# A change to a kernel

A Trainium2 kernel in Tile. Each change is traced through the code before it is run; then its result is given, and at the end why.

## The inputs

From the reference program:

~~~python
D_MODEL = 1024
BATCH = 1
SEQ = 2048
DEPTH = 1
CTX_LEN = 256
GRID_W = 64
EPS = 1e-6
MIX_WIDTH = D_MODEL
GLA_WIDTH = MIX_WIDTH // 2
DIFF_WIDTH = MIX_WIDTH - GLA_WIDTH
GLA_HEADS = 4
GLA_DV = GLA_WIDTH // GLA_HEADS
GLA_DK = GLA_DV // 2
GLA_QK = GLA_HEADS * GLA_DK
GLA_GATE_RANK = 16
GLA_GATE_NORM = 16.0
GLA_CHUNK = 64
DIFF_HEADS = 4
DIFF_DV = DIFF_WIDTH // DIFF_HEADS
DIFF_DH = DIFF_DV // 2
ROPE_BASE = 10000.0
ROPE_AXIS_DIM = DIFF_DH // 2
Q_BLOCK = 128
FFN_HIDDEN = ((8 * D_MODEL // 3 + 255) // 256) * 256
IN_SIZES = (GLA_QK, GLA_QK, GLA_WIDTH, GLA_WIDTH, 2 * GLA_GATE_RANK, DIFF_WIDTH, DIFF_WIDTH, DIFF_WIDTH)
W_IN_COLS = sum(IN_SIZES)
kernel_name = "hymba_gla_diffattn_dit_block"
_drawn_inputs = setup_inputs
def setup_inputs(seed: int = 0) -> dict:
    key = jax.random.key(seed)
    ks = jax.random.split(key, 20)
    f32 = jnp.float32
    nrm = lambda k, shape, s: jax.random.normal(k, shape, f32) * s
    return {
        "x": nrm(ks[0], (BATCH, SEQ, D_MODEL), 1.0),
        "c": nrm(ks[1], (BATCH, D_MODEL), 1.0),
        "ctx": nrm(ks[2], (BATCH, CTX_LEN, D_MODEL), 1.0),
        "c_ctx": nrm(ks[3], (D_MODEL,), 1.0),
        "w_mod": nrm(ks[4], (DEPTH, D_MODEL, 6 * D_MODEL), 0.5 * D_MODEL ** -0.5),
        "b_mod": nrm(ks[5], (DEPTH, 6 * D_MODEL), 0.01),
        "norm1_g": 1.0 + nrm(ks[6], (DEPTH, D_MODEL), 0.02),
        "w_in": nrm(ks[7], (DEPTH, D_MODEL, W_IN_COLS), D_MODEL ** -0.5),
        "gla_gate_up": nrm(ks[8], (DEPTH, 2, GLA_GATE_RANK, GLA_QK), GLA_GATE_RANK ** -0.5),
        "gla_gate_bias": nrm(ks[9], (DEPTH, 2, GLA_QK), 0.1),
        "gla_norm_g": 1.0 + nrm(ks[10], (DEPTH, GLA_DV), 0.02),
        "diff_q_norm_g": 1.0 + nrm(ks[11], (DEPTH, DIFF_DH), 0.02),
        "diff_k_norm_g": 1.0 + nrm(ks[12], (DEPTH, DIFF_DH), 0.02),
        "diff_lambda_q": nrm(ks[13], (DEPTH, 2, DIFF_DH), 0.1),
        "diff_lambda_k": nrm(ks[14], (DEPTH, 2, DIFF_DH), 0.1),
        "diff_norm_g": 1.0 + nrm(ks[15], (DEPTH, DIFF_DV), 0.02),
        "w_out": nrm(ks[16], (DEPTH, MIX_WIDTH, D_MODEL), MIX_WIDTH ** -0.5),
        "norm2_g": 1.0 + nrm(ks[17], (DEPTH, D_MODEL), 0.02),
        "w_ffn_in": nrm(ks[18], (DEPTH, D_MODEL, 2 * FFN_HIDDEN), D_MODEL ** -0.5),
        "w_ffn_out": nrm(ks[19], (DEPTH, FFN_HIDDEN, D_MODEL), FFN_HIDDEN ** -0.5),
    }
def setup_inputs(seed=0):
    import zlib
    import numpy as np
    out = dict(_drawn_inputs(seed))
    spreads = {}
    factors = {'ctx': 4.672,
     'b_mod': 4.206,
     'norm1_g': 8.0,
     'gla_gate_bias': 8.0,
     'gla_norm_g': 8.0,
     'diff_q_norm_g': 8.0,
     'diff_k_norm_g': 8.0,
     'diff_lambda_q': 8.0,
     'diff_lambda_k': 8.0,
     'diff_norm_g': 8.0,
     'norm2_g': 8.0}
    for name, (base, spread) in spreads.items():
        noise = np.random.default_rng([zlib.crc32(name.encode()), seed]).standard_normal(out[name].shape)
        drawn = base * np.exp(spread * noise) if base else spread * noise
        out[name] = __import__('jax').numpy.asarray(drawn.astype(out[name].dtype))
    for name, factor in factors.items():
        out[name] = (out[name] * factor).astype(out[name].dtype)
    return out
~~~

## The kernel

This version passes the check below. Parts that the changes do not touch are left out, as marked.

~~~python
import math
from contextlib import ExitStack
import numpy as np
import concourse.bass as bass
import concourse.tile as tile
from concourse import mybir
from concourse.masks import make_identity
from concourse._compat import with_exitstack
F32 = mybir.dt.float32
F32R = mybir.dt.float32r
AF = mybir.ActivationFunctionType
ALU = mybir.AluOpType
AX = mybir.AxisListType
PSUM = bass.MemoryType.PSUM
DRAM = bass.MemoryType.DRAM
P = 128
D = 1024
KT = 8
SEQ = 2048
CTX = 256
NK = SEQ + CTX
NG = NK // 256
NT = SEQ // P
HID = 2816
NH = HID // P
EPS = 1e-6
LAM_INIT = 0.8 - 0.6 * math.exp(-0.3 * 0)
GCOLS = 1568
# ... lines 29 to 41 stand in the diff
WPOOL = (0,)
VF = tuple(t for t in range(NK // P) if t % 6 in VFP)
VH = tuple(t for t in range(NK // P) if t not in VF)
LEVELS = (1, 2, 4, 8, 16, 32, 64)
@with_exitstack
def dit_block(ctx: ExitStack, tc: tile.TileContext, x, c, cx, c_ctx, w_mod, b_mod, norm1_g, w_in, gate_up,
              gate_bias, gla_g, qn_g, kn_g, lam_q, lam_k, diff_g, w_out, norm2_g, w_fi, w_fo,
              cosf, sinf, lmask, out, dbg=None):
    nc = tc.nc
    V, S, T, G = nc.vector, nc.scalar, nc.tensor, nc.gpsimd
    ST, LR, SR = nc.sync, nc.sync, nc.sync
    load = nc.sync.dma_start
# ... lines 54 to 59 left out
    dram = ctx.enter_context(tc.tile_pool(name="dram", bufs=1, space=DRAM))
# ... lines 61 to 66 left out
    def mul(o, a, b, eng=None):
        (eng or V).tensor_tensor(out=o, in0=a, in1=b, op=ALU.mult)
    def add(o, a, b, eng=None):
        (eng or V).tensor_tensor(out=o, in0=a, in1=b, op=ALU.add)
    def sub(o, a, b, eng=None):
        (eng or V).tensor_tensor(out=o, in0=a, in1=b, op=ALU.subtract)
    def split(hi, lo, src):
        S.activation(hi, src, AF.Copy)
        sub(lo, src, f(hi))
    def mm3(ps, a, b, start, stop, **how):
        T.matmul(ps, a[0], b[0], start=start, stop=False, **how)
        T.matmul(ps, a[0], b[1], start=False, stop=False, **how)
        T.matmul(ps, a[1], b[0], start=False, stop=stop, **how)
# ... lines 80 to 89 left out
    cc = cols[:, 0:16].rearrange("p (s k) -> p k s", k=KT)
    n1g, n2g = cols[:, 16:24], cols[:, 24:32]
    b2col = cols[:, 32:48]
    Tall = ctile("Tall", [P, NT + 2, 4])
# ... lines 94 to 96 left out
    A1 = ctile("A1", [P, 2, KT])
    B1 = ctile("B1", [P, 2, KT])
    A2 = ctile("A2", [P, KT])
    B2 = ctile("B2", [P, KT])
    gw = ctile("gw", [32, 4, 2, 64])
    l0all = ctile("l0all", [P, NT, 4])
    neglam = ctile("neglam", [P, 1])
    glagain = ctile("glagain", [P, P])
    gt_d = [dtile("gt1", [P, D]), dtile("gt2", [P, D])]
    hd = [(dtile(f"hdh{g}", [P, KT, 256], F32R), dtile(f"hdl{g}", [P, KT, 256], F32R)) for g in range(NG)]
    rs_d = [dtile(f"rs{t}", [P, 512]) for t in range(NT)]
    qi_d = [dtile(f"qi{t}", [P, 512]) for t in range(NT)]
    oi_d = [dtile(f"oi{t}", [P, 512]) for t in range(NT)]
    su_d = [(dtile(f"sf{t}", [64, 512]), dtile(f"ub{t}", [64, 512])) for t in range(NT)]
    q_d = [dtile(f"q{u}", [P, 4, SEQ], F32R) for u in "hl"]
    k_d = [dtile(f"k{u}", [P, 4, NK], F32R) for u in "hl"]
    v_d = {"f": dtile("vf", [P, len(VF), 512]), "h": dtile("vh", [P, len(VH), 512], F32R),
           "l": dtile("vl", [P, len(VH), 512], F32R)}
    md_d = [[dtile(f"md{h}_{t}", [P, P]) for t in range(NT)] for h in range(4)]
    x1_d = [dtile(f"x1_{t}", [P, D]) for t in range(NT)]
    h2_d = [[dtile(f"h2_{k}{b}", [P, 4, 512]) for b in range(2)] for k in range(2)]
    act_d = [[dtile(f"act{h}{b}", [P, 4, NH, P]) for b in range(2)] for h in range(2)]
    def rms_rstd(pool, ss, n, width, nm):
        sd = pool.tile([P, width], F32, name=nm + "_sd", tag=nm + "_sd")
        S.activation(sd, ss, AF.Sqrt, bias=eps_t, scale=1.0 / n)
        rs = pool.tile([P, width], F32, name=nm + "_rs", tag=nm + "_rs")
        V.reciprocal(rs, sd)
        return rs
    def modulated(xin, pool, psp, Ac, Bc, dest, done=None, hb=2):
        xn = []
        for t in range(2):
            n_t = pool.tile([P, D], F32, name="xn", tag="xn")
            ss = pool.tile([P, 1], F32, name="ss", tag="ss")
            S.activation(n_t, xin[t], AF.Square, accum_out=ss)
            rs = rms_rstd(pool, ss, D, 1, "n")
            V.tensor_scalar(out=n_t, in0=xin[t], scalar1=rs, scalar2=None, op0=ALU.mult)
            xn.append(n_t)
        yield
        for kp in range(KT // 2):
            ps = psp.tile([P, 2, 256], F32, name="tp", tag="tp")
            ht = pool.tile([P, 2, 256], F32, name="ht", tag="ht", bufs=hb)
            hi, lo = dest(kp)
            for j in range(2):
                k = 2 * kp + j
                for t in range(2):
                    T.transpose(ps[:, j, t * P:(t + 1) * P], xn[t][:, k * P:(k + 1) * P], ident)
            for j in range(2):
                k = 2 * kp + j
                V.tensor_scalar(out=ht[:, j, :], in0=ps[:, j, :], scalar1=Ac[:, k:k + 1], scalar2=Bc[:, k:k + 1],
                                op0=ALU.mult, op1=ALU.add)
            split(hi, lo, ht)
# ... lines 148 to 150 left out
    with ExitStack() as st:
        wsa = st.enter_context(tc.tile_pool(name="s12a", bufs=1, reuse_waits="tile"))
        hsh = st.enter_context(tc.tile_pool(name="s12h", bufs=2, reuse_waits="tile"))
        wsb = st.enter_context(tc.tile_pool(name="s12b", bufs=1, reuse_waits="tile"))
        st1 = st.enter_context(ExitStack())
        wp = st1.enter_context(tc.tile_pool(name="s1w", bufs=1, reuse_waits="tile"))
        wk = st1.enter_context(tc.tile_pool(name="s1k", bufs=2, reuse_waits="tile"))
        raw = st1.enter_context(tc.tile_pool(name="s1r", bufs=2, reuse_waits="tile"))
        ps_mm = st1.enter_context(tc.tile_pool(name="s1mm", bufs=4, space=PSUM, reuse_waits="tile"))
        ps_tp = st1.enter_context(tc.tile_pool(name="s1tp", bufs=2, space=PSUM, reuse_waits="tile"))
        ps_t4 = st1.enter_context(tc.tile_pool(name="s1t4", bufs=2, space=PSUM, reuse_waits="tile"))
# ... lines 162 to 166 left out
        for t in range(2):
            xt = wk.tile([P, D], F32, name="xt", tag="xt")
            S.dma_start(xt, x[0, (NT - 2 + t) * P:(NT - 1 + t) * P, :])
            xin0.append(xt)
# ... lines 171 to 174 left out
        cch = wp.tile([P, KT, 2], F32R, name="cch")
        ccl = wp.tile([P, KT, 2], F32R, name="ccl")
        split(cch, ccl, cc)
        pmod = [ps_mm.tile([P, 512], F32, name="mm", tag="mm") for _ in range(4)]
        for k in range(KT):
# ... lines 180 to 198 left out
            for j in range(4):
                js = slice(j * 512, (j + 1) * 512)
# ... lines 201 to 205 left out
        V.tensor_scalar(out=dgain, in0=cols[:, 48:49], scalar1=1.0 - LAM_INIT, scalar2=None, op0=ALU.mult)
# ... lines 207 to 246 left out
        V.tensor_reduce(out=le, in_=lq.rearrange("p (z d) -> p z d", d=64), axis=AX.X, op=ALU.add)
        S.activation(le, le, AF.Exp)
        V.scalar_tensor_tensor(out=neglam, in0=le[:, 1:2], scalar=-LAM_INIT, in1=le[:, 0:1], op0=ALU.add, op1=ALU.subtract)
# ... lines 250 to 274 left out
                dst = wk.tile([P, D], F32, name="xt", tag="xt")
# ... lines 276 to 290 left out
        tiles = {}
        def build(g):
            s = 1 if g == 0 else 0
            xin = list(xin0) if g == NG - 1 else []
            for t in range(2 - len(xin)):
                xt = wk.tile([P, D], F32, name="xt", tag="xt")
# ... lines 297 to 313 left out
        def proj(g, t, i):
            hh, hl = tiles[g]
# ... lines 316 to 347 left out
            rs = rms_rstd(wk, ss, 64, 8, "qk")
# ... lines 349 to 386 left out
        for _ in build(NG - 1):
# ... lines 388 to 390 left out
        with tc.manual_schedule(engines={mybir.EngineType.PE}):
# ... lines 392 to 418 left out
        wk = st.enter_context(tc.tile_pool(name="s2k", bufs=2, reuse_waits="tile"))
        gl = st.enter_context(tc.tile_pool(name="s2g", bufs=2, reuse_waits="tile"))
        gz = st.enter_context(tc.tile_pool(name="s2z", bufs=1, reuse_waits="tile"))
        ps_mm = st.enter_context(tc.tile_pool(name="s2mm", bufs=3, space=PSUM, reuse_waits="tile"))
        ps_z = st.enter_context(tc.tile_pool(name="s2zz", bufs=1, space=PSUM, reuse_waits="tile"))
        ps_lv = st.enter_context(tc.tile_pool(name="s2lv", bufs=2, space=PSUM, reuse_waits="tile"))
        ps_gm = st.enter_context(tc.tile_pool(name="s2gm", bufs=2, space=PSUM, reuse_waits="tile"))
# ... lines 426 to 439 left out
        def load_h(g):
            if g < 2:
                hts[g] = tiles[g]
            elif g < NG:
                hh = hsh.tile([P, KT, 256], F32R, name="hh", tag="hh")
                hl = hsh.tile([P, KT, 256], F32R, name="hl", tag="hl")
# ... lines 446 to 467 left out
        def gproj(tt, cols_=(3, 0, 1, 2)):
            g, t = divmod(tt, 2)
            lt = tt - 2
            hh, hl = hts[g]
# ... lines 472 to 508 left out
        def gla_chunk(tt):
# ... lines 510 to 512 left out
            if lat:
# ... lines 514 to 522 left out
                at = gl.tile([P, 4, P], F32, name="at", tag="at")
# ... lines 524 to 581 left out
                S0 = gl.tile([P, 4, P], F32, name="S", tag="S")
# ... lines 583 to 585 left out
                S1 = gl.tile([P, 4, P], F32, name="S", tag="S")
# ... lines 587 to 600 left out
                S1 = gl.tile([P, 4, P], F32, name="S", tag="S")
# ... lines 602 to 612 left out
        with tc.manual_schedule(engines={mybir.EngineType.PE}):
            first, second, late = None, None, []
            for slot in range(2 * NG + 2):
# ... lines 616 to 627 left out
                seq = [q_ for q_ in (first, second) * 6 if q_ is not None]
# ... lines 629 to 631 left out
                seq = iter(seq)
                for u in units:
                    acc_ += u
                    while cnt * step + step / 2 < acc_:
                        q_ = next(seq, None)
# ... lines 637 to 646 left out
                first = gla_chunk(slot) if slot < 2 * NG else None
    marks = []
    with ExitStack() as st:
        sm = st.enter_context(tc.tile_pool(name="s3m", bufs=6, reuse_waits="tile"))
        pa = st.enter_context(tc.tile_pool(name="s3pa", bufs=4, reuse_waits="tile"))
        kv = st.enter_context(tc.tile_pool(name="s3kv", bufs=1, reuse_waits="tile"))
        ap = st.enter_context(tc.tile_pool(name="s3a", bufs=3, reuse_waits="tile"))
        sp = st.enter_context(tc.tile_pool(name="s3s", bufs=2, reuse_waits="tile"))
        qp = st.enter_context(tc.tile_pool(name="s3q", bufs=2, reuse_waits="tile"))
        kp_ = st.enter_context(tc.tile_pool(name="s3k", bufs=3, reuse_waits="tile"))
        pb = st.enter_context(tc.tile_pool(name="s3pb", bufs=PB, reuse_waits="tile"))
        ps_s = st.enter_context(tc.tile_pool(name="s3ps", bufs=NS, space=PSUM, reuse_waits="tile"))
        ps_t = st.enter_context(tc.tile_pool(name="s3pt", bufs=NTB, space=PSUM, reuse_waits="tile"))
        ps_o = st.enter_context(tc.tile_pool(name="s3po", bufs=NO, space=PSUM, reuse_waits="tile"))
# ... lines 661 to 676 left out
        def load_v(h, n):
# ... lines 678 to 680 left out
            for u, m, dt, ld in (("f", nf, F32, load), ("h", nh, F32R, loadr), ("l", nh, F32R, loadr)):
                if m:
                    v.append(kv.tile([P, m, P], dt, name=f"v{u}{n}", tag=f"v{u}{n}"))
# ... lines 684 to 692 left out
        def load_q(h, qb, half):
            qd = [[qp.tile([P, 256], F32R, name=f"q{u}{c_}", tag=f"q{u}{c_}") for c_ in range(2)] for u in "hl"]
            o0 = qb * 512 + half * 256
            for u in range(2):
                for c_ in range(2):
                    for r_ in range(2):
                        loadr(qd[u][c_][r_ * 64:(r_ + 1) * 64, :], q_d[u][c_ * 64:(c_ + 1) * 64, h, o0:o0 + 256])
            qs_[h, qb, half] = qd
        def score_stream():
            later, ring = [], iter(range(64))
            for bi, (h, qb, i0, nq) in enumerate(blocks):
                as_[bi] = []
                for i in range(i0, i0 + nq):
                    qd = qs_[h, qb, i // 2]
                    qc = slice(i % 2 * P, (i % 2 + 1) * P)
                    pr = [(pa if next(ring) % (4 + PB) < 4 else pb).tile([P, NK], F32, name="p0", tag="p0"), sp.tile([P, NK], F32, name="p1", tag="p1")]
                    as_[bi].append(pr[0])
                    ls = []
                    for c_ in range(2):
                        mx = sm.tile([P, 5], F32, name="mx", tag="mx")
                        for j, (o0, n) in enumerate(CH):
                            ps = ps_s.tile([P, 512], F32, name="s", tag="s")
                            T.matmul(ps[:, 0:n], qd[0][c_][:, qc], ks_[h, c_][:, o0:o0 + n], start=True, stop=False)
                            T.matmul(ps[:, 0:n], qd[1][c_][:, qc], ks_[h, c_][:, o0:o0 + n], start=False, stop=True)
                            V.tensor_scalar(out=pr[c_][:, o0:o0 + n], in0=ps[:, 0:n], scalar1=1.0, scalar2=-3.0e38,
                                            op0=ALU.mult, op1=ALU.max, accum_out=mx[:, j:j + 1])
                            if j == len(CH) - 1:
                                nm = sm.tile([P, 1], F32, name="nm", tag="nm")
                                V.tensor_reduce(out=nm, in_=mx, axis=AX.X, op=ALU.max, negate=True)
                                l = l0all[:, qb * 4 + i, h:h + 1] if c_ == 0 else sm.tile([P, 1], F32, name="l1", tag="l1")
                                S.activation(pr[c_], pr[c_], AF.Exp, bias=nm, accum_out=l)
                                ls.append(l)
                                if c_ == 1:
                                    later.append([CD, combine(pr, ls, bi == len(blocks) - 1 and i >= i0 + nq - 2)])
# ... lines 727 to 734 left out
        def combine(pr, ls, last):
            def go():
# ... lines 737 to 739 left out
                V.tensor_scalar(out=cf, in0=ls[0], scalar1=r1, scalar2=neglam, op0=ALU.mult, op1=ALU.mult)
                for e, o0, o1 in CSPLIT:
                    p0, p1 = pr[0][:, o0:o1], pr[1][:, o0:o1]
                    if e == 0 or last:
                        V.scalar_tensor_tensor(out=p0, in0=p1, scalar=cf, in1=p0, op0=ALU.mult, op1=ALU.add)
                    else:
                        V.tensor_scalar(out=p1, in0=p1, scalar1=cf, scalar2=None, op0=ALU.mult)
                        add(p0, p1, p0, G)
            return go
        def av_stream():
            ats, po, ending = {}, None, []
            NB = len(blocks) * NKT
            for p in range(NB + LOOK + 4):
                if p < NB:
# ... lines 754 to 758 left out
                    if kt % 6 in VFP:
                        at = ap.tile([P, 4, P], F32, name="at", tag="at", bufs=LOOK + 2)
                        S.activation(at[:, 0:nq, :], pt[:, 0:nq, :], AF.Copy)
                        ats[p] = (at,)
                    else:
                        ah = ap.tile([P, 4, P], F32R, name="ah", tag="at", bufs=LOOK + 2)
                        al = ap.tile([P, 4, P], F32R, name="al", tag="al", bufs=LOOK + 2)
                        split(ah[:, 0:nq, :], al[:, 0:nq, :], pt[:, 0:nq, :])
# ... lines 767 to 773 left out
                if 0 <= a < NB:
# ... lines 775 to 778 left out
                    at, v = [t_[:, 0:nq, :] for t_ in ats.pop(a)], vs_[h, kt]
                    if kt % 6 in VFP:
                        T.matmul(po[:, 0:nq, :], v[0], at[0], start=kt == 0, stop=kt == NKT - 1)
                    else:
                        mm3(po[:, 0:nq, :], v, at, kt == 0, kt == NKT - 1)
                    if kt == NKT - 1:
                        ot = ap.tile([P, 4, P], F32, name="ot", tag="ot", bufs=1)
                        S.activation(ot[:, 0:nq, :], po[:, 0:nq, :], AF.Copy)
                        ending.append([1, av_end(h, qb * 4 + i0, nq, ot)])
                    if qb == 0 and kt % 6 == 5 and h < 3:
                        load_v(h + 1, kt // 6)
                if p >= NB - NKT:
                    marks.append(tc.cur_priority)
                yield
        def av_end(h, t0, nq, ot):
            def go():
                pn = ps_t.tile([P, 4, P], F32, name="t", tag="t")
                for i in range(nq):
                    T.transpose(pn[:, i, :], ot[:, i, :], ident)
                on = ap.tile([P, 4, P], F32, name="on", tag="on", bufs=1)
                S.activation(on[:, 0:nq, :], pn[:, 0:nq, :], AF.Copy)
# ... lines 800 to 812 left out
        with tc.manual_schedule(engines=MS):
            av = av_stream()
            done = 0
            for n, _ in enumerate(score_stream()):
# ... lines 817 to 823 left out
                while due[done] <= n:
                    next(av)
                    done += 1
            for _ in av:
                pass
    with ExitStack() as st:
# ... lines 830 to 863 stand in the diff
                split(*wo[k], w)
        def gla_out(lt, mixt):
            lo, hi = slice(0, 64), slice(64, 128)
            St = gl.tile([P, 4, P], F32, name="S", tag="S")
            load(St[lo].rearrange("p h d -> p (h d)"), su_d[lt][0])
            if lt == NT - 1:
                load(St[hi].rearrange("p h d -> p (h d)"), sb_d)
            else:
                Ub = gl.tile([P, 4, P], F32, name="Ub", tag="Ub")
                load(Ub[hi].rearrange("p h d -> p (h d)"), su_d[lt + 1][1])
                for h in range(4):
                    V.scalar_tensor_tensor(out=St[hi, h, :], in0=state["St"][hi, h, :], scalar=Tall[hi, lt + 3, h:h + 1],
                                           in1=Ub[hi, h, :], op0=ALU.mult, op1=ALU.add)
            state["St"] = St
            qi = gl.tile([P, 4, P], F32, name="qq", tag="qq", bufs=1)
            load(qi.rearrange("p h t -> p (h t)"), qi_d[lt])
            oi = gl.tile([P, 4, P], F32, name="kk", tag="kk", bufs=1)
            load(oi.rearrange("p h d -> p (h d)"), oi_d[lt])
            rt = gl.tile([P, 512], F32, name="vv", tag="vv", bufs=1)
            load(rt, rs_d[lt])
            po = ps_gm.tile([P, 4, P], F32, name="gm", tag="gm")
# ... lines 885 to 891 stand in the diff
            rs = rms_rstd(gl, ss, P, 4, "g")
            mul(rt.rearrange("p (h d) -> p h d", d=P), rt.rearrange("p (h d) -> p h d", d=P),
                glagain[:, None, :].broadcast_to([P, 4, P]), G)
            mul(oi, oi, rs.unsqueeze(2).broadcast_to([P, 4, P]))
            mul(mixt, rt, oi.rearrange("p h d -> p (h d)"))
        ready = {}
        def prep(lt):
# ... lines 899 to 905 stand in the diff
            ml = ph.tile([P, KT, P], F32R, name="ml", tag="ml")
            ss = pp.tile([P, 4], F32, name="ss4", tag="ss4")
            l2 = pp.tile([P, 4], F32, name="l2", tag="l2")
            for h in range(4):
                S.activation(mh[:, h, :], mx[:, 512 + h * P:512 + (h + 1) * P], AF.Square, accum_out=ss[:, h:h + 1])
            V.scalar_tensor_tensor(out=l2, in0=l0all[:, lt, :], scalar=P * EPS, in1=l0all[:, lt, :],
                                   op0=ALU.mult, op1=ALU.mult)
            add(ss, ss, l2)
            sd = pp.tile([P, 4], F32, name="sd4", tag="sd4")
            S.activation(sd, ss, AF.Sqrt, scale=1.0 / P)
            rs = pp.tile([P, 4], F32, name="rs4", tag="rs4")
            V.reciprocal(rs, sd)
            for h in range(4):
                hs = slice(512 + h * P, 512 + (h + 1) * P)
                S.activation(mx[:, hs], mx[:, hs], AF.Copy, scale=rs[:, h:h + 1])
            ready[lt] = (mh, ml, xt)
            for u in (1, 0):
                yield
                pt = ps_tp.tile([P, 4, P], F32, name="tp", tag="tp")
                for j in range(4):
                    k = 4 * u + j
                    T.transpose(pt[:, j, :], mx[:, k * P:(k + 1) * P], ident)
                if u == 0:
                    split(mh[:, 0:4, :], ml[:, 0:4, :], pt)
                else:
                    S.activation(mh[:, 4:8, :], pt, AF.Copy, scale=dgain)
                    V.scalar_tensor_tensor(out=ml[:, 4:8, :], in0=pt, scalar=dgain, in1=f(mh[:, 4:8, :]),
                                           op0=ALU.mult, op1=ALU.subtract)
        def main(lt):
            mh, ml, xt = ready.pop(lt)
            x1 = x1s[lt] = xt
            for j, order in enumerate((ORD0, ORD1)):
                ps = ps_mm.tile([P, 512], F32, name="mm", tag="mm")
                js = slice(j * 512, (j + 1) * 512)
                for k in order:
                    mm3(ps, (mh[:, k, :], ml[:, k, :]), (wo[k][0][:, js], wo[k][1][:, js]), k == order[0], k == order[-1])
                    if k == order[-1]:
                        mul(ps, ps, gt1[:, js])
                        add(x1[:, js], ps, xt[:, js])
                        if j == 1:
                            G.dma_start(x1_d[lt], x1)
                    yield
        def mod2(g):
            b, o0 = (g % 4) // 2, (g % 2) * 256
            xn = []
            for t in range(2):
                n_t = xnp.tile([P, D], F32, name="xn", tag="xn")
# ... lines 953 to 959 stand in the diff
                ps = ps_tp.tile([P, 2, 256], F32, name="tp", tag="tp")
                kk, k0 = kp // 2, 2 * (kp % 2)
                if g >= 4:
                    ht = hb[kk][b][:, k0:k0 + 2, o0:o0 + 256]
                else:
                    ht = htp.tile([P, 2, 256], F32, name="ht", tag="ht")
                for j in range(2):
                    k = 2 * kp + j
                    for t in range(2):
                        T.transpose(ps[:, j, t * P:(t + 1) * P], xn[t][:, k * P:(k + 1) * P], ident)
                for j in range(2):
                    k = 2 * kp + j
                    V.tensor_scalar(out=ht[:, j, :], in0=ps[:, j, :], scalar1=A2[:, k:k + 1], scalar2=B2[:, k:k + 1],
                                    op0=ALU.mult, op1=ALU.add)
                if g < 4:
                    store(h2_d[kk][b][:, k0:k0 + 2, o0:o0 + 256], ht)
                if g == 4 and kp == 3:
                    early_ops()
                yield
        def early_ops():
            (b11, b12), (b21, b22) = hb
            split(*slots[0], b11)
# ... lines 982 to 1013 stand in the diff
                slots[i] = slot(sl0 if i < 2 else sl1, i)
            if i == 1:
                add(b11, b11, b12)
            if i == 4:
                sub(b12, b22, b11)
            if i == 5:
                sub(b21, b21, b11)
            split(*slots[i], (b11, b11, b21, b12, b12, b21, b22)[i])
        def last_group():
            xt = h2p.tile([P, 2, D], F32, name="lx", tag="hb00")
            xn = h2p.tile([P, 2, D], F32, name="lxn", tag="hb01")
            ht = h2p.tile([P, KT, 256], F32, name="lht", tag="hb10")
            ss = tmp.tile([P, 2], F32, name="lss", tag="lss")
            for t in range(2):
                load(xt[:, t, :], x1_d[t])
            for t in range(2):
                S.activation(xn[:, t, :], xt[:, t, :], AF.Square, accum_out=ss[:, t:t + 1])
            rs = rms_rstd(tmp, ss, D, 2, "l")
            for t in range(2):
                V.tensor_scalar(out=xn[:, t, :], in0=xt[:, t, :], scalar1=rs[:, t:t + 1], scalar2=None, op0=ALU.mult)
            yield
            for kp in range(KT // 2):
                ps = ps5.tile([P, 2, 256], F32, name="p1", tag="p1")
                for j in range(2):
                    for t in range(2):
                        k = 2 * kp + j
                        T.transpose(ps[:, j, t * P:(t + 1) * P], xn[:, t, k * P:(k + 1) * P], ident)
                for j in range(2):
                    k = 2 * kp + j
                    V.tensor_scalar(out=ht[:, k, :], in0=ps[:, j, :], scalar1=A2[:, k:k + 1], scalar2=B2[:, k:k + 1],
                                    op0=ALU.mult, op1=ALU.add)
# ... lines 1045 to 1047 left out
        work = [(1, j) for j in range(NH)] + [(0, j) for j in reversed(range(NH))]
        raws, kept, sums = {}, {}, {}
        def fetch(n):
            j = work[n][1]
            w = rwp.tile([P, KT, 2, P], F32, name="wi", tag="wi")
            for u in range(2):
                load(w[:, :, u, :], w_fi[0, :, u * HID + j * P:u * HID + (j + 1) * P].rearrange("(k p) n -> p k n", p=P))
            raws[n] = w
        def weights(n, i):
            if n == NH:
                return
            if i == 0:
                w = raws.pop(n)
                a11, a12, a21, a22 = [w[:, 4 * k:4 * k + 4, u, :] for u in range(2) for k in range(2)]
                sums[n] = a11, None, a12, None, a21, a22, None
            a11, s2, a12, s3, a21, a22, _ = sums[n]
            if i == 1:
                s2 = tmp.tile([P, 4, P], F32, name="s2", tag="s2")
                s3 = tmp.tile([P, 4, P], F32, name="s3", tag="s3")
                sub(s3, a11, a21)
                add(a21, a21, a22)
                sub(s2, a21, a11)
# ... lines 1070 to 1076 stand in the diff
            bk, new = SEQ_P[i]
            if new:
                banks[bk] = ps5.tile([P, 512], F32, name=f"p{bk}", tag=f"p{bk}")
            ps = banks[bk]
            wh_, wl_ = kept[n - 1, i] if n == NH else kept[n, i]
            if n == i == 0:
                for u, v in ((wh_, 0), (wh_, 1), (wl_, 0)):
                    for k in range(4):
                        T.matmul(ps, u[:, k, :], slots[0][v][:, k, :], start=u is wh_ and v == k == 0,
                                 stop=u is wl_ and k == 3)
                return ps
            for k in range(4):
                mm3(ps, (wh_[:, k, :], wl_[:, k, :]), (slots[i][0][:, k, :], slots[i][1][:, k, :]),
                    new and k == 0, k == 3, skip_group_check=not new)
            return ps
        def etile(nm, bufs):
            e[nm] = ep.tile([P, 512], F32, name=nm, tag=nm, bufs=bufs)
            return e[nm]
        def finish(n, i, ps):
            half, j = work[n]
            if i == 0:
                S.activation(etile("e1", 2), ps, AF.Copy)
# ... lines 1099 to 1111 left out
                add(e["e1"], ps, e["e1"])
                S.activation(e["e1"], e["e1"], AF.Silu)
                mul(e["e2"], e["e2"], e["e1"])
                store(act_d[half][1][:, :, j, :], e["e2"].rearrange("p (t n) -> p t n", n=P))
        HC = NH // 2
        downs, chunks = {}, {}
        def tokens(lt, c_, ar, pair):
# ... lines 1119 to 1136 stand in the diff
                if n == 3 and i == 0:
                    hb0 = h2_blocks()
                    for k in range(2):
                        for b in range(2):
                            load(hb0[k][b], h2_d[k][b])
                if n == 6 and i == 0:
                    sub(hb0[0][1], hb0[1][1], hb0[0][1])
                ps = product(n, i)
                finish(n, i, ps)
                if n == NH - 1:
# ... lines 1147 to 1209 stand in the diff
_INS = ["x", "c", "ctx", "c_ctx", "w_mod", "b_mod", "norm1_g", "w_in", "gla_gate_up", "gla_gate_bias", "gla_norm_g",
        "diff_q_norm_g", "diff_k_norm_g", "diff_lambda_q", "diff_lambda_k", "diff_norm_g", "w_out", "norm2_g",
        "w_ffn_in", "w_ffn_out"]
def _constants():
    t = np.arange(SEQ)
    row = (t // 64).astype(np.float32)
    col = (t % 64).astype(np.float32)
# ... lines 1217 to 1224 left out
def kernel(**inputs):
# ... lines 1226 to 1229 left out
    for name in _INS:
        a = np.ascontiguousarray(inputs[name])
        arrays[f"in_{name}"] = a
        args.append(nc.dram_tensor(f"in_{name}", a.shape, mybir.dt.from_np(a.dtype), kind="ExternalInput").ap())
    for name, a in _constants().items():
        arrays[f"const_{name}"] = a
        args.append(nc.dram_tensor(f"const_{name}", a.shape, mybir.dt.from_np(a.dtype), kind="ExternalInput").ap())
    res = nc.dram_tensor("res", (1, SEQ, D), F32, kind="ExternalOutput").ap()
# ... lines 1238 to 1241 left out
~~~

## The check

Each version is built for the chip and then run in the instruction-level simulator with its race detector on. The run must end, and the outputs must be finite and agree with the reference within bounds. A version can fail by a data race, a semaphore race, a deadlock, NaN or inf, wrong values, a read of memory that it has not written, or a refusal by the build. The simulator fills memory that was never written with NaN and refuses most reads of bytes that still belong to an earlier tile. Tile gives a tile its slot at its first write; tiles of one tag take their slots in the order in which the code first writes them, while other ready work may be reordered; a deadlock over slots is found when the kernel is built.

## Change 1, to the kernel above

~~~diff
--- before.py
+++ after.py
@@ -29,13 +29,12 @@
 NS, NTB, NO = 4, 3, 1
 GA, GB, EQB, DEFER = 2, 5, 2, 4
 ORD0, ORD1 = (4, 5, 6, 7, 3, 2, 1, 0), (0, 1, 2, 3, 4, 5, 6, 7)
-AHEAD = 3
+AHEAD, EARLY = 3, 6
 PREP, MOD = (0, 7, 13), (1, 8, 10, 12, 14)
 BKP, BX, TLAG, MT = (7, 15, 23, 31), 42, 18, (2, 10, 18, 24, 44)
 FIRST, LAST = (4,), (4,)
 CD, LAG, LOOK = 4, 12, 2
 MS = {mybir.EngineType.PE}
-MS5 = {mybir.EngineType.PE, mybir.EngineType.DVE, mybir.EngineType.Activation}
 BKL = (3, 6, 9, 12)
 PB, VFP = 6, (0, 3)
 CSPLIT = ((2, 0, 1152), (2, 1152, 2304))
@@ -830,34 +829,37 @@
         h2p = st.enter_context(tc.tile_pool(name="s45h", bufs=1, reuse_waits="tile"))
         pad = st.enter_context(tc.tile_pool(name="s45pad", bufs=1, side="right"))
         G.memset(pad.tile([P, 56], F32, name="pad"), 0.0)
+        sl0 = st.enter_context(tc.tile_pool(name="s45o", bufs=1, reuse_waits="tile"))
         rsk = st.enter_context(ExitStack())
         st6 = st.enter_context(ExitStack())
-        sl0 = st6.enter_context(tc.tile_pool(name="s45o", bufs=1, reuse_waits="tile"))
         def h2_blocks():
             return [[h2p.tile([P, 4, 512], F32, name=f"hb{k}{b}", tag=f"hb{k}{b}") for b in range(2)] for k in range(2)]
         def slot(pool, i):
-            return [pool.tile([P, 4, 512], F32R, name=f"o{i}{u}", tag=f"o{i}{u}") for u in "hl"]
-        hb = h2_blocks()
+            return [first.pop((i, u)) if (i, u) in first else
+                    pool.tile([P, 4, 512], F32R, name=f"o{i}{u}", tag=f"o{i}{u}") for u in "hl"]
+        hb, first = h2_blocks(), {}
         slots = {i: slot(sl0, i) for i in range(2)}
         st1 = st.enter_context(ExitStack())
-        xp = [st1.enter_context(tc.tile_pool(name=f"s4x{u}", bufs=2, side="right", reuse_waits="tile")) for u in range(2)]
-        xnp = st1.enter_context(tc.tile_pool(name="s4n", bufs=2, side="right", reuse_waits="tile"))
+        xlp = rsk.enter_context(tc.tile_pool(name="s4xl", bufs=1, side="right", reuse_waits="tile"))
         gp = st1.enter_context(tc.tile_pool(name="s4gt", bufs=1, reuse_waits="tile"))
         htp = st1.enter_context(tc.tile_pool(name="s4ht", bufs=2, reuse_waits="tile"))
         wp = st1.enter_context(tc.tile_pool(name="s4w", bufs=1, reuse_waits="tile"))
         ph = st1.enter_context(tc.tile_pool(name="s4h", bufs=2, reuse_waits="tile"))
-        pp = st1.enter_context(tc.tile_pool(name="s4p", bufs=2, reuse_waits="tile"))
-        gl = st1.enter_context(tc.tile_pool(name="s4g", bufs=2, reuse_waits="tile"))
-        wk = st1.enter_context(tc.tile_pool(name="s4k", bufs=2, reuse_waits="tile"))
         ps_gm = st1.enter_context(tc.tile_pool(name="s4gm", bufs=1, space=PSUM, reuse_waits="tile"))
         ps_tp = st1.enter_context(tc.tile_pool(name="s4tp", bufs=3, space=PSUM, reuse_waits="tile"))
         ps_mm = st1.enter_context(tc.tile_pool(name="s4mm", bufs=4, space=PSUM, reuse_waits="tile"))
+        st1e = st1.enter_context(ExitStack())
+        xp = st1e.enter_context(tc.tile_pool(name="s4x", bufs=4, side="right", reuse_waits="tile"))
+        xnp = st1e.enter_context(tc.tile_pool(name="s4n", bufs=2, side="right", reuse_waits="tile"))
+        pp = st1e.enter_context(tc.tile_pool(name="s4p", bufs=2, reuse_waits="tile"))
+        gl = st1e.enter_context(tc.tile_pool(name="s4g", bufs=2, reuse_waits="tile"))
+        wk = st1e.enter_context(tc.tile_pool(name="s4k", bufs=2, reuse_waits="tile"))
         gt1 = gp.tile([P, D], F32, name="gt1")
         load(gt1, gt_d[0])
         state = {}
         wo = {k: tuple(wp.tile([P, D], F32R, name=f"wo{u}_{k}") for u in "hl") for k in ORD1}
         for n, k in enumerate(ORD0):
-            pool, tag = {3: (xnp, "xn"), 2: (xnp, "xn"), 1: (ph, "mh"), 0: (ph, "ml")}.get(k, (xp[k // 2 % 2], "xt"))
+            pool, tag = {3: (xnp, "xn"), 2: (xnp, "xn"), 1: (ph, "mh"), 0: (ph, "ml")}.get(k, (xp, "xt"))
             w = pool.tile([P, D], F32, name="wr", tag=tag)
             load(w, w_out[0, k * P:(k + 1) * P, :])
             with tc.high_priority(offset=tc.cur_priority - marks[3 + 2 * n]):
@@ -885,7 +887,7 @@
             for h in range(4):
                 T.matmul(po[:, h, :], qi[:, h, :], St[:, h, :], start=True, stop=True)
             add(oi, po, oi)
-            sq = gl.tile([P, 4, P], F32, name="at", tag="at", bufs=1)
+            sq = mixt.rearrange("p (h d) -> p h d", d=P)
             S.activation(sq, oi, AF.Square)
             ss = gl.tile([P, 4], F32, name="gss", tag="gss")
             V.tensor_reduce(out=ss, in_=sq, axis=AX.X, op=ALU.add)
@@ -899,7 +901,7 @@
             mx = pp.tile([P, D], F32, name="mx", tag="mx")
             for h in range(4):
                 load(mx[:, 512 + h * P:512 + (h + 1) * P], md_d[h][lt])
-            xt = xp[lt // 2 % 2].tile([P, D], F32, name="xt", tag="xt")
+            xt = (xp if lt else xlp).tile([P, D], F32, name="xt", tag="xt")
             load(xt, x[0, lt * P:(lt + 1) * P, :])
             gla_out(lt, mx[:, 0:512])
             mh = ph.tile([P, KT, P], F32R, name="mh", tag="mh")
@@ -953,7 +955,7 @@
                 ss = wk.tile([P, 1], F32, name="ss", tag="ss")
                 S.activation(n_t, x1s[2 * g + t], AF.Square, accum_out=ss)
                 rs = rms_rstd(wk, ss, D, 1, "n")
-                S.activation(n_t, x1s[2 * g + t], AF.Copy, scale=rs)
+                V.tensor_scalar(out=n_t, in0=x1s[2 * g + t], scalar1=rs, scalar2=None, op0=ALU.mult)
                 xn.append(n_t)
             yield
             for kp in range(KT // 2):
@@ -982,32 +984,7 @@
             sub(b12, b22, b12)
             add(b11, b11, b12)
             split(*slots[1], b11)
-        x1s = {}
-        with tc.manual_schedule(engines=MS):
-            for _ in prep(NT - 1):
-                pass
-            for lt in reversed(range(NT)):
-                seq = {}
-                if lt:
-                    p_ = prep(lt - 1)
-                    for n in PREP:
-                        seq.setdefault(n, []).append(p_)
-                if lt % 2 and lt + 1 < NT:
-                    m_ = mod2((lt + 1) // 2)
-                    for n in MOD:
-                        seq.setdefault(n, []).append(m_)
-                for n, _ in enumerate(main(lt)):
-                    for q_ in seq.get(n, ()):
-                        next(q_, None)
-        st1.close()
         SEQ_P = ((0, True), (1, True), (0, False), (2, True), (3, True), (2, False), (3, False))
-        sl1 = st6.enter_context(tc.tile_pool(name="s5o", bufs=1, reuse_waits="tile"))
-        rwp = rsk.enter_context(tc.tile_pool(name="s5r", bufs=2, side="right", reuse_waits="tile"))
-        opp = st6.enter_context(tc.tile_pool(name="s5w", bufs=7, side="right", reuse_waits="tile"))
-        tmp = st6.enter_context(tc.tile_pool(name="s5t", bufs=1, side="right", reuse_waits="tile"))
-        ep = st6.enter_context(tc.tile_pool(name="s5e", bufs=1, side="right", reuse_waits="tile"))
-        ps5 = st6.enter_context(tc.tile_pool(name="s5ps", bufs=2, space=PSUM, reuse_waits="tile"))
-        slots[6] = slot(sl1, 6)
         def rebuild(blocks, i, fresh):
             (b11, b12), (b21, b22) = blocks
             if fresh:
@@ -1070,7 +1047,11 @@
                 sums[n] = a11, s2, a12, s3, a21, a22, s2
             if i == 6:
                 sub(s2, a12, s2)
-            kept[n, i] = [opp.tile([P, 4, P], F32R, name=f"w{u}", tag=f"w{u}") for u in "hl"]
+            if n == NH - 1 and i == 6:
+                w = rwp.tile([P, KT, 2, P], F32R, name="wi", tag="wi")
+                kept[n, i] = w[:, 0:2].rearrange("p a b n -> p (a b) n"), w[:, 2:4].rearrange("p a b n -> p (a b) n")
+            else:
+                kept[n, i] = [opp.tile([P, 4, P], F32R, name=f"w{u}", tag=f"w{u}") for u in "hl"]
             split(*kept[n, i], sums[n][i])
         banks, e = [None] * 4, {}
         def product(n, i):
@@ -1119,18 +1100,65 @@
             load(ar, act_d[lt // 8][lt // 4 % 2][:, lt % 4, c_ * HC:(c_ + 1) * HC])
             split(*pair, ar)
             chunks[lt, c_] = pair
+        def first_pair(t):
+            return [h2p.tile([P, HC, P], F32R, name=f"c{t}{u}", tag=f"hb{t}{u}") for u in range(2)]
+        waiting = []
+        def down_weights(dd, js):
+            b, m = js[0] // len(js) % 2, len(js)
+            w = sl0.tile([P, m, 512], F32, name="wo", tag=f"o{b}h")
+            load(w, w_fo[0, js[0] * P:(js[0] + m) * P, dd * 512:(dd + 1) * 512].rearrange("(j p) n -> p j n", p=P))
+            if dd == 0 and js[0] == 0 or dd == 1 and js[0] in (2, 4):
+                for z in range(0, m, 2):
+                    v = (z if dd == 0 else js[0] - 2) // 2
+                    wt = sl0.tile([P, 2, 2, 512], F32R, name="wot", tag=f"o{v}l")
+                    for q in range(2):
+                        split(wt[:, q, 0], wt[:, q, 1], w[:, z + q])
+                        downs[dd, js[z + q]] = wt[:, q, 0], wt[:, q, 1]
+            else:
+                waiting.extend((dd, j, w[:, z]) for z, j in enumerate(js))
+        def place_weights():
+            for dd, j, w in waiting:
+                wt = wop.tile([P, 2, 512], F32R, name="wot", tag="wot")
+                split(wt[:, 0], wt[:, 1], w)
+                downs[dd, j] = wt[:, 0], wt[:, 1]
+            waiting.clear()
+        x1s = {}
+        with tc.manual_schedule(engines=MS):
+            for _ in prep(NT - 1):
+                pass
+            for lt in reversed(range(1, NT)):
+                seq = {}
+                p_ = prep(lt - 1)
+                for n in PREP:
+                    seq.setdefault(n, []).append(p_)
+                if lt % 2 and lt + 1 < NT:
+                    m_ = mod2((lt + 1) // 2)
+                    for n in MOD:
+                        seq.setdefault(n, []).append(m_)
+                for n, _ in enumerate(main(lt)):
+                    for q_ in seq.get(n, ()):
+                        next(q_, None)
+            st1e.close()
+            rwp = rsk.enter_context(tc.tile_pool(name="s5r", bufs=2, side="right", reuse_waits="tile"))
+            opp = st6.enter_context(tc.tile_pool(name="s5w", bufs=6, side="right", reuse_waits="tile"))
+            tmp = st6.enter_context(tc.tile_pool(name="s5t", bufs=1, side="right", reuse_waits="tile"))
+            fetch(0)
+            for n, _ in enumerate(main(0)):
+                if n % 2 == 0 and n // 2 < EARLY:
+                    weights(0, n // 2)
+        st1.close()
+        sl1 = st6.enter_context(tc.tile_pool(name="s5o", bufs=1, reuse_waits="tile"))
+        ep = st6.enter_context(tc.tile_pool(name="s5e", bufs=1, side="right", reuse_waits="tile"))
+        ps5 = st6.enter_context(tc.tile_pool(name="s5ps", bufs=2, space=PSUM, reuse_waits="tile"))
+        first[6, "h"] = sl1.tile([P, 4, 512], F32R, name="o6h", tag="o6h")
         flat = [(n, i) for n in range(len(work)) for i in range(7)]
-        with tc.manual_schedule(engines=MS5):
-            with tc.high_priority(offset=100):
-                fetch(0)
-                for m in range(AHEAD):
-                    weights(*flat[m])
+        with tc.manual_schedule(engines=MS):
             fetch(1)
             late = last_group()
             for m, (n, i) in enumerate(flat):
                 if n == 0 and i < 5:
-                    rebuild(hb, i + 2, i != 4)
-                if m + AHEAD < len(flat):
+                    rebuild(hb, i + 2, True)
+                if EARLY <= m + AHEAD < len(flat):
                     weights(*flat[m + AHEAD])
                 if n == 1 and i < 6:
                     next(late, None)
@@ -1147,63 +1175,59 @@
                     rebuild(hb0, i, True)
                 if i == 6 and n + 2 < len(work) and n + 2 != NH:
                     fetch(n + 2)
-                if n == len(work) - 1 and i in (0, 4):
-                    t = i // 4
-                    ar = rwp.tile([P, KT * 2 * P], F32, name="ar", tag="wi")
-                    tokens(8 + t, 0, ar[:, 0:HC * P].rearrange("p (j t) -> p j t", t=P),
-                           [h2p.tile([P, 2048], F32R, name=f"c{t}{u}", tag=f"hb{t}{u}")[:, 0:HC * P]
-                            .rearrange("p (j t) -> p j t", t=P) for u in range(2)])
+                if n == len(work) - 3 and i == 0:
+                    tokens(8, 0, h2p.tile([P, HC, P], F32, name="ar", tag="hb10"), first_pair(0))
+                if n == len(work) - 1:
+                    if i in (1, 2):
+                        down_weights(0, range(4 * i - 4, 4 * i))
+                    if i == 4:
+                        ar = rwp.tile([P, KT * 2 * P], F32, name="ar", tag="wi")
+                        tokens(9, 0, ar[:, 0:HC * P].rearrange("p (j t) -> p j t", t=P), first_pair(1))
         st6.close()
         rsk.close()
         gtp = st.enter_context(tc.tile_pool(name="s6g", bufs=1, reuse_waits="tile"))
-        op_ = st.enter_context(tc.tile_pool(name="s6o", bufs=2, reuse_waits="tile"))
-        wrp = st.enter_context(tc.tile_pool(name="s6r", bufs=3, reuse_waits="tile"))
+        acp = st.enter_context(tc.tile_pool(name="s6a", bufs=4, reuse_waits="tile"))
+        wop = st.enter_context(tc.tile_pool(name="s6w", bufs=NH - 2, reuse_waits="tile"))
         arp = st.enter_context(tc.tile_pool(name="s6ar", bufs=2, reuse_waits="tile"))
-        acp = st.enter_context(tc.tile_pool(name="s6a", bufs=4, reuse_waits="tile"))
-        wop = st.enter_context(tc.tile_pool(name="s6w", bufs=NH + 2, reuse_waits="tile"))
         ps6 = st.enter_context(tc.tile_pool(name="s6ps", bufs=4, space=PSUM, reuse_waits="tile"))
-        def down_weights(dd, j):
-            w = wrp.tile([P, 512], F32, name="wo", tag="wo")
-            load(w, w_fo[0, j * P:(j + 1) * P, dd * 512:(dd + 1) * 512])
-            wt = wop.tile([P, 2, 512], F32R, name="wot", tag="wot")
-            split(wt[:, 0], wt[:, 1], w)
-            downs[dd, j] = wt[:, 0], wt[:, 1]
         def next_tokens(lt, c_):
             tokens(lt, c_, arp.tile([P, HC, P], F32, name="ar", tag="ar"),
                    [acp.tile([P, HC, P], F32R, name=f"a{u}", tag=f"a{u}") for u in "hl"])
         pairs = [(dd, lt) for dd in range(2) for lt in (*range(8, 16, 2), *range(0, 8, 2))]
-        with tc.manual_schedule(engines=MS5):
+        with tc.manual_schedule(engines=MS):
             for n, (dd, lt) in enumerate(pairs):
                 js = slice(dd * 512, (dd + 1) * 512)
-                ps, x1t = [], []
+                ps = [ps6.tile([P, 512], F32, name="o", tag="o") for _ in range(2)]
+                x1t = []
                 for c_ in range(2):
                     nx = (n, 1) if c_ == 0 else (n + 1, 0)
                     if n == 0 and c_ == 0:
-                        for j in range(HC):
-                            down_weights(0, j)
+                        place_weights()
                     if nx[0] < len(pairs):
                         for t in range(2):
                             next_tokens(pairs[nx[0]][1] + t, nx[1])
                     if n == 0 and c_ == 0:
-                        for j in range(HC, NH):
-                            down_weights(0, j)
+                        for j in range(8, NH, 4):
+                            down_weights(0, range(j, min(j + 4, NH)))
+                            place_weights()
                         gt2 = gtp.tile([P, D], F32, name="gt2")
                         load(gt2, gt_d[1])
-                    if c_ == 0:
+                    if c_ == 1:
                         for t in range(2):
-                            ps.append(ps6.tile([P, 512], F32, name="o", tag="o"))
-                            x1t.append(op_.tile([P, 512], F32, name="x1t", tag="x1t"))
+                            x1t.append(h2p.tile([P, 512], F32, name="x1t", tag=f"hb{t}0"))
                             load(x1t[t], x1_d[lt + t][:, js])
                     for j in range(c_ * HC, (c_ + 1) * HC):
                         ah, al = zip(*[chunks[lt + t, c_] for t in range(2)])
                         for t in range(2):
                             mm3(ps[t], (ah[t][:, j - c_ * HC, :], al[t][:, j - c_ * HC, :]), downs[dd, j], j == 0, j == NH - 1)
-                        if n == 5 and j < 2:
-                            down_weights(1, j)
-                        if n == 7 and j + 2 < NH:
-                            down_weights(1, j + 2)
+                        if n == 5 and j == 0:
+                            down_weights(1, range(2))
+                            place_weights()
+                        if n == 7 and j % 2 and j + 1 < NH:
+                            down_weights(1, range(j + 1, j + 3))
+                            place_weights()
                 for t in range(2):
-                    o = op_.tile([P, 512], F32, name="ot", tag="ot", bufs=2)
+                    o = h2p.tile([P, 512], F32, name="ot", tag=f"hb{t}1")
                     mul(o, ps[t], gt2[:, js])
                     add(x1t[t], o, x1t[t])
                     store(out[0, (lt + t) * P:(lt + t + 1) * P, js], x1t[t])
~~~

### Trace

1. Hunks in order.
- Constants: `EARLY` = 6 added, `MS5` dropped.
- Pools: `sl0` leaves `st6` and lives to the end. `xp` becomes one pool of 4, `xlp` is new, and `xp`, `xnp`, `pp`, `gl`, `wk` go into `st1e`. `slot` consults a dict `first`.
- `gla_out`: `sq` aliases `mixt`. `prep`: `xt` comes from `xp`, or from `xlp` for lt = 0.
- `mod2`: the scaling moves from ACT to DVE.
- The stage 4 loop moves below the stage 5 helpers, and `main(0)` runs interleaved with early weights.
- `weights`: the last operand of n = 21 goes to tag `wi`; `opp` has 6 buffers instead of 7.
- Stage 6: w_out tiles pass through `sl0`, `wop` has NH-2 = 20, and `x1t`/`ot` use the `hb` tags.

2. Names. `first` held a generator in stage 2, but `hb, first = h2_blocks(), {}` rebinds it before the first `slot` call. `first[6, "h"]` is popped by `rebuild(hb, 6, True)` at n = 0, i = 4, which makes only `o6l` anew. At n = 21 the dict is empty and both tiles are new. `fetch`, `weights` and `place_weights` name `rwp`, `opp`, `tmp`, `wop`; each is bound before its first call (`fetch(0)` follows the `rwp` line, `place_weights` follows `wop`). No printed use of `MS5`, `op_` or `wrp` remains.

3. Pool nesting. Left: h2p, sl0, gp, htp, wp, ph, pp, gl, wk. Right: pad, xlp, xp, xnp. `st1e.close()` pops wk, gl, pp and xnp, xp, the tops of both sides. rwp, opp and tmp are then stacked right above xlp. `st1.close()` pops ph downward on the left, where nothing newer stands. `st6.close()` pops ep, tmp, opp, then `rsk` pops rwp and xlp. Each side closes in stack order.

4. Does `main(0)` touch a closed pool? It reads mh/ml (`ph`), `wo` (`wp`), `gt1` (`gp`), `ps_mm`, and xt of lt = 0, which comes from `xlp`. `prep(0)` ran in full during `main(1)`: PREP has three entries for a generator with two yields. `mod2(1)` needs five steps, MOD has five, the last at 14 of 16 yields. Tiles 0 and 1 go through `x1_d` to `last_group`. So nothing closed is read.

5. Four `xt` slots: at lt = 13, tiles 15, 14, 13 are live and `prep(12)` takes the fourth at n = 0. `mod2(7)` reads 15 and 14 from n = 1. At lt = 12, `prep(11)` takes the slot of 15 or that of 14, whose readers precede it in program order. The same holds down to lt = 2. The four `wr` loads (k = 4..7) use these slots first and are read by their splits. No cycle.

6. `sq` as `mixt`: is anything in mx[:, 0:512] needed when the square lands? The md loads fill columns 512 up. `S.activation(sq, oi, AF.Square)` writes, `V.tensor_reduce` reads, and `mul(mixt, rt, ...)` overwrites at the end, a tracked WAR. The transposes of mx come after. Closed. The DVE form in `mod2` takes `rs` as a [P, 1] scalar, legal, with Tile supplying the semaphore the Trainium skill demands for a same-engine read-after-write.

7. Early weights. `main(0)` has 16 yields; n = 0, 2, .., 10 call weights(0, 0..5), filling the six `opp` slots. Then `EARLY <= m + AHEAD` first holds at m = 3: weights(0, 6) takes the slot of (0, 0), whose product ran at m = 0. m = 4 gives (1, 0), replacing (0, 1), read at m = 1. Nothing is skipped or done twice. In steady state m..m+3 are live, 4 of 6.

8. Can six buffers survive n = 22, which rereads `kept[n - 1, i]`? (21, 0..5) fill six; (21, 6) goes to `wi`. weights(22, ..) returns. (23, 0) is written at m = (22, 4) and takes the slot of (21, 0), last read by product(22, 0). (23, 6) at (23, 3) takes that of (23, 0), read at (23, 0). Closed.

9. `wi` slots: raw 20 in A, raw 21 in B. At (21, 3) the kept tile takes A; raw 20's last reader was weights(20, 6) at (20, 3). fetch(23) at (21, 6) takes B, last read by weights(21, 6). fetch(24) at (22, 6) takes A, and it stands after `ps = product(n, i)`, so product(22, 6) has been traced. The views w[:, 0:2] and w[:, 2:4] merge 2 x 2 blocks of 128 with strides 256 and 128, contiguous, giving [P, 4, 128] each, disjoint. Legal.

10. `sl0` reuse at n = 43. i = 1: `w` takes `o0h`, and `wt` takes `o0l` (v = 0) and `o1l` (v = 1). Slot 1's low half is read by product(43, 1), traced earlier in the same trip. i = 2: `o1h`, also past product(43, 1). Rows j = 4..7 stay in `waiting` and `o1h` is not retaken before `place_weights()` reads it (next user is j = 12). Tags: 8 and 16 give b = 0, 12 gives 1, 20 with m = 2 gives 20//2%2 = 0. Each is followed by its splits, so reuse only stalls.

11. `wop` and dd = 1. dd = 0 uses 18 tiles (j = 4..21); n = 5 adds two, 20 of 20. At n = 7, j = 1: rows 2, 3 go to `o0l`, replacing downs[0, 0..1], whose last matmuls at j = 0, 1 precede the call. j = 3: `o1l` replaces 2, 3. j = 5: two `wop` tiles replace 4, 5; this goes on to j = 19 for rows 20, 21. All 22 rows are made before n = 8, and no replaced row is read again. PE order agrees with slot order.

12. The `hb` tags. At n = 41, `ar` takes hb10 and the pair hb00/hb01; `act_d[1]` was completed at n = 21. At n = 43, i = 4, hb10/hb11 follow, after the split that reads `ar`. In stage 6, n = 0: c_ = 0 matmuls read these chunks, then `x1t` loads at c_ = 1 into hb00 and hb10, and `ot` writes hb01 and hb11 at the end. Later trips wait on the previous store. Later chunks come from `acp`: two live pairs of two fit four.

13. Does freeing DVE and ACT from `MS5` open a deadlock? PE stays in code order, and same-tag first writes keep code order, so steps 7 to 12 give every slot wait an earlier instruction. PSUM: 1 + 3 + 4 banks to `st1.close()`, then 4 x 2, then 4.

14. Space. Stage 4 before `st1e.close()`: left 32768 + 32768 + 4096 + 4096 + 65536 + 16384 = 155648; pp 8448, gl 14528, wk 192 (small tiles at 32 bytes); right 224 + 4096 + 16384 + 8192 = 28896. Total 207712. During `main(0)`: 155648 + 224 + 4096 + 16384 + 24576 + about 4192 = 205120. Stage 5: opp -4096, xlp +4096, unchanged. Stage 6: 32768 x 2 + 4096 + 45056 + 81920 + 11264 + 224 = 208096, against 206048 before. The limit is about 208 KiB, about 212,800, leaving about 4,700 for constants. Printed constants (gw 2048, glagain 512, identity about 512, Tall 288, l0all 256, cols about 280, small ones) come to near 4.2 KB. Some constants are left out, so this fits narrowly without proof.

15. Weighing: no ordering or value fault appears. The riskiest new access is product(22, 6) reading the `wi` tile while fetch(24) wants its slot, closed by the fetch standing after `product(n, i)`. The remaining doubt is the tight space in step 14 and pools opened inside a manual schedule. The forecast is a pass.

Verdict before the run: it passes the check (chance of passing: 82 in 100).

### Result

The version passed the check.

## Why change 1 passed

A near version deadlocked:

~~~text
DeadlockException: Deadlock detected!
Tile o6h_22034 (needed by I-22036, InstActivation from kernel.py::73) is waiting for a slot of tag 'o6h' (without tag= or offset=, a tile's tag is its name) of pool 's5o' (bufs=1); all of that tag's slots are held by o6h_18860.
Tile s2_22117 (needed by I-22121, InstTensorTensor from kernel.py::71) is waiting for a slot of tag 's2' (without tag= or offset=, a tile's tag is its name) of pool 's5t' (bufs=1); all of that tag's slots are held by s2_21841.
[cut]
~~~

From that version to this one:

~~~diff
--- before.py
+++ after.py
@@ -1048,5 +1048,9 @@
             if i == 6:
                 sub(s2, a12, s2)
-            kept[n, i] = [opp.tile([P, 4, P], F32R, name=f"w{u}", tag=f"w{u}") for u in "hl"]
+            if n == NH - 1 and i == 6:
+                w = rwp.tile([P, KT, 2, P], F32R, name="wi", tag="wi")
+                kept[n, i] = w[:, 0:2].rearrange("p a b n -> p (a b) n"), w[:, 2:4].rearrange("p a b n -> p (a b) n")
+            else:
+                kept[n, i] = [opp.tile([P, 4, P], F32R, name=f"w{u}", tag=f"w{u}") for u in "hl"]
             split(*kept[n, i], sums[n][i])
         banks, e = [None] * 4, {}
~~~

The riskiest place is n = 22, which makes no operands (`if n == NH: return`) and reads `kept[n - 1, i]`. All seven operands of n = 21 must therefore outlive their own products, while `opp` fell from `bufs=7` to `bufs=6`.

With AHEAD = 3, weights(21, 6) is traced at (21, 3). A seventh tile in `opp` would need the slot of (21, 0), whose last reader is product(22, 0). PE is held to code order by `manual_schedule(engines=MS)`, and product(21, 6), which needs that operand, comes before product(22, 0). That is a cycle.

`if n == NH - 1 and i == 6:` sends the seventh operand to tag `wi` instead. The tag has two slots, and weights(20, 6) at (20, 3) was the last reader of the one it takes, since no fetch is made for n = 22. fetch(24) comes after product(22, 6).

The near version lacks only these lines. Its printed message fits, though it is cut before any `opp` pair: `s2_21841` is likely the `s2` of n = 21, held until the missing operand is split, and `s2_22117` that of n = 23. `o6h_18860` is likely held by the blocked product(21, 6). The rule is the check's slot rule together with the code's PE order. The build stopped there, so the near version gives no program.

On a chip. No chip run of this version is shown, and a pass in the simulator leaves that open.

The trace in hindsight. Step 8 decided it: it asked whether six buffers survive n = 22 and closed on `(21, 6) goes to wi`. Step 9 showed that the borrowed slot is free and is not retaken too early. The near version confirms that this was the real danger. One name in step 1 is wrong, without effect on the verdict: the stage 6 tiles that pass through `sl0` hold `w_fo`, which `down_weights` loads, and not `w_out`, which stage 4 loads. The pass settles step 14's narrow space total, which rested partly on left-out constants, and step 15's doubt about pools opened inside a manual schedule. The contents of `ep` and the left-out lines around `finish` and `last_group` were not traced; the stage 5 loop itself is printed in full.

To carry over. When a change shrinks a pool whose tiles a later pass reads again, count the operands alive across that pass, and check whether the next slot's last reader stands behind the new tile's own consumer on an engine kept in code order.
